# A change to a kernel

A Trainium2 kernel in raw Bass. Each change is traced through the code before it is run; then its result is given, and at the end why.

## The inputs

From the reference program:

~~~python
D_MODEL = 1024
BATCH = 1
SEQ = 512
DEPTH = 2
N_MIXERS = 2
N_SSD_LAYERS = (DEPTH + 1) // 2
N_HGRN_LAYERS = DEPTH // 2
SSD_EXPAND = 2
SSD_D_INNER = SSD_EXPAND * D_MODEL
SSD_HEAD_DIM = 64
SSD_N_HEADS = SSD_D_INNER // SSD_HEAD_DIM
SSD_N_GROUPS = 4
SSD_HEADS_PER_GROUP = SSD_N_HEADS // SSD_N_GROUPS
SSD_D_STATE = 128
SSD_CONV_WIDTH = 4
SSD_CHUNK = 128
SSD_BC_DIM = SSD_N_GROUPS * SSD_D_STATE
SSD_CONV_DIM = SSD_D_INNER + 2 * SSD_BC_DIM
SSD_IN_DIM = SSD_D_INNER + SSD_CONV_DIM + SSD_N_HEADS
HGRN_EXPAND = 128
HGRN_N_HEADS = D_MODEL // HGRN_EXPAND
HGRN_HEAD_V = D_MODEL // HGRN_N_HEADS
HGRN_CHUNK = 64
HGRN_IN_DIM = 4 * D_MODEL
D_FF = 4 * D_MODEL
PLE_DIM = 256
DEEPNORM_ALPHA = (2.0 * DEPTH) ** 0.25
DEEPNORM_BETA = (8.0 * DEPTH) ** -0.25
LN_EPS = 1e-5
RMS_EPS = 1e-5
DEPTH_2 = 1
N_MEM = 256
MIX_WIDTH = D_MODEL
MEM_HEADS = 4
MEM_WIDTH = MIX_WIDTH // 4
MEM_HEAD_DIM = MEM_WIDTH // MEM_HEADS
MAIN_WIDTH = MIX_WIDTH - MEM_WIDTH
MLA_HEADS = 12
def setup_inputs(seed=0):
    out = dict(first_inputs(seed))
    for name, value in second_inputs(seed + 1).items():
        if name != "x":
            out[name + "_2"] = value
    return out
def setup_inputs(seed=0):
    import zlib
    import numpy as np
    out = dict(_drawn_inputs(seed))
    spreads = {}
    factors = {'ssd_conv_b': 6.378,
     'ssd_d': 8.0,
     'ssd_norm_w': 8.0,
     'hgrn_norm_w': 8.0,
     'norm_g_l0_2': 8.0,
     'q_norm_g_l0_2': 8.0,
     'kv_norm_g_l0_2': 8.0,
     'mem_norm_g_l0_2': 8.0,
     'final_norm_g_2': 2.785}
    for name, (base, spread) in spreads.items():
        noise = np.random.default_rng([zlib.crc32(name.encode()), seed]).standard_normal(out[name].shape)
        drawn = base * np.exp(spread * noise) if base else spread * noise
        out[name] = __import__('jax').numpy.asarray(drawn.astype(out[name].dtype))
    for name, factor in factors.items():
        out[name] = (out[name] * factor).astype(out[name].dtype)
    return out
~~~

## The kernel

This version passes the check below. Parts that the changes do not touch are left out, as marked.

~~~python
from contextlib import ExitStack
import numpy as np
import concourse.bass as bass
from concourse import mybir
ALU = mybir.AluOpType
ACT = mybir.ActivationFunctionType
AX = mybir.AxisListType
F32 = mybir.dt.float32
I32 = mybir.dt.int32
F32R = mybir.dt.float32r
ds = bass.ds
P = 128
T = 512
NT = T // P
D = 1024
KD = D // P
HALF = 512
NHALF = D // HALF
DEPTH = 2
ALPHA = (2.0 * DEPTH) ** 0.25
LN_EPS = 1e-5
# ... lines 22 to 27 stand in the diff
KP = PLE // P
S_IN = 2 * D
S_HEADS, S_P, S_GROUPS, S_N = 32, 64, 4, 128
S_HPG = S_HEADS // S_GROUPS
S_Z, S_X, S_B = 0, S_IN, 2 * S_IN
S_C = S_B + S_GROUPS * S_N
S_DT = S_C + S_GROUPS * S_N
DT_ROW = P - S_HEADS
SPLITS = {"bc": 0, "x01": 4, "x23": 8, "z": 12}
GROUP_SPLITS = 20
KS = S_IN // P
CONV_BLOCKS = 24
TAPS = 4
H_HEADS = 8
LEVELS = 7
NMEM = 256
MT = NMEM // P
Q_LORA, KV_LORA, ROPE = 384, 256, 32
HR = ROPE // 2
NOPE, V_HEAD = 64, 64
QK = NOPE + ROPE
A_HEADS, M_HEADS, M_HEAD = 12, 4, 64
MEM_W = 256
KQ, KKV = Q_LORA // P, KV_LORA // P
A_SCALE = 1.0 / float(np.sqrt(QK))
M_SCALE = 1.0 / float(np.sqrt(M_HEAD))
O_KV, O_QM, O_GATE = Q_LORA, Q_LORA + KV_LORA + ROPE, Q_LORA + KV_LORA + ROPE + MEM_W
C_ID, C_TRI, C_ONE, C_MASK = 0, P, 2 * P, 3 * P
C_FREQ = C_MASK + (LEVELS + 1) * P
C_ALL = C_FREQ + HR
A_CW, A_CB, A_ROWS = 0, TAPS * CONV_BLOCKS, (TAPS + 1) * CONV_BLOCKS
B_G, B_B, B_SN, B_NG, B_MG, B_QG, B_KG, B_HG = 0, 32, 64, 80, 88, 96, 99, 101
B_ROWS = 102
QUARTERS = 4
MLP_UNITS = ("up0", "up1", "down0", "down1")
TWO_PI = 2.0 * np.pi
PI_A = 6.28125
PI_B = float(np.float32(TWO_PI - PI_A))
PI_C = float(TWO_PI - PI_A - PI_B)
MAGIC = 1.5 * 2.0 ** 23
PI_CAP = 3.1415925
def shape_constants():
    c = np.zeros((P, C_ALL), np.float32)
    r = np.arange(P)
    c[:, C_ID:C_ID + P] = np.eye(P)
    c[:, C_TRI:C_TRI + P] = r[:, None] <= r[None, :]
    c[:, C_ONE:C_ONE + P] = 1.0
    for n in range(LEVELS):
        h = 64 >> n
        s, l = r[:, None], r[None, :]
        c[:, C_MASK + n * P:C_MASK + (n + 1) * P] = (s // (2 * h) == l // (2 * h)) & (s % (2 * h) < h) & (l % (2 * h) >= h)
# ... lines 79 to 84 stand in the diff
        self.table = {}
    def stage(self, stage, uses, turns=1):
        per = [0] * 8
        for name, b in uses:
            self.table[stage, name] = (b, self.before[b] + per[b], b)
            per[b] += 1
        for name, b in uses:
            bank, first, _ = self.table[stage, name]
            self.table[stage, name] = (bank, first, per[bank])
        for b in range(8):
            self.before[b] += per[b] * turns
    def at(self, stage, name, i=0):
        bank, first, per = self.table[stage, name]
        return bank, first + i * per
def first_and_last(k, n):
    return {"start": k == 0, "stop": k == n - 1}
def build(nc, x, p, cst, par_a, par_b, w_ssd, w_dt, dt_bias, a_log, d_skip, w_ssd_out, w_hgrn, w_hgrn_out,
          ln_g, ln_b, w_mlp1, w_mlp2, w_gate, w_proj, mem, pos, w_mla, w_uq, w_ukv, w_mem, w_mla_out, fin_g, out):
    with ExitStack() as ctx:
        def sb(name, shape, dt=F32):
            return ctx.enter_context(nc.sbuf_tensor(name, shape, dt))
        def sem(name):
            return ctx.enter_context(nc.semaphore(name))
        col_a = sb("col_a", [P, A_ROWS])
        posi = sb("posi", [P, NT])
        st6 = sb("st6", [P, NT, 2, 6])
        mv = sb("mv", [P, NT, 2])
        ms = sb("ms", [P, NT, 3])
        slots = [sb(f"slot{s}", [P, 4096]) for s in range(2)]
        slots_base = nc.sbuf_base - 2 * 4 * 4096
        res = sb("res", [P, NT, D])
        res_base = nc.sbuf_base - 4 * NT * D
        rn = sb("rn", [P, NT, D])
        fT = sb("fT", [P, KD, T])
        fT_base = nc.sbuf_base - 4 * KD * T
        gb = sb("gb", [P, 2, D])
# ... lines 121 to 128 stand in the diff
        psum = ctx.enter_context(nc.psum_tensor("psum", [P, 8, HALF], F32))
        tri = con[:, C_TRI:C_TRI + P]
        ones = con[:, C_ONE:C_ONE + P]
        at = [0]
# ... lines 133 to 139 stand in the diff
            if len(shape) == 3:
                v = v.rearrange("p (a b c) -> p a b c", a=shape[0], b=shape[1])
            return v
        xdt = carve(NT, HALF)
        xw = carve(NT, HALF)
        xr = carve(NT, HALF)
        zs = carve(NT, HALF)
        prev = carve(NT - 1, HALF)
        yT_b = carve(KD, T)
        yT_a = carve(KD, T)
        assert at[0] == 17920
        ring_first = at[0]
        at[0] += 3 * KD * 256
        cv = carve(3, T)
        BT = carve(T)
        assert at[0] == 26112
        CT = carve(T)
        Btok = carve(NT, P)
        CBm = carve(NT, P)
        ybuf = carve(HALF)
        yoff = carve(HALF)
        small = carve(5, S_HEADS)
        dbias, aneg, dskip, dtmp, _ = [small[:, n, :] for n in range(5)]
        dt_all = carve(NT, S_HEADS)
        da_twice = carve(NT, 2 * S_HEADS)
        da = da_twice[:, :, 0:S_HEADS]
        acs = carve(NT, S_HEADS)
        tot = carve(NT, S_HEADS)
        decay_end = carve(NT, S_HEADS)
        ecs = carve(NT, S_HEADS)
        edec = carve(NT, S_HEADS)
        ssq = carve(S_GROUPS, NT)
        srs = carve(2, S_GROUPS, NT)
        sp1, sp2 = [zs[:, 1, n * P:(n + 1) * P].rearrange("p (t h) -> p t h", t=NT) for n in range(2)]
        wdt = xw[:].rearrange("p t d -> p (t d)")[:, KD * P:KD * P + KD * S_HEADS].rearrange("p (k n) -> p k n", k=KD)
# ... lines 175 to 187 stand in the diff
        bc_lo = over("bc_lo", gb_base, KD, 256)
        x_lo, z_lo = over("x_lo", slots_base, KD, HALF), over("z_lo", slots_base + 4 * 4096, KD, HALF)
        rings = [part(f"ring{n}", ring_first + n * KD * 256, KD, 256) for n in range(3)]
        z_his = [part(f"z_hi{n}", ring_first + n * KD * 256, KD, HALF) for n in range(2)]
        yT_hi = [over("yT_hi_a", fT_base, KD, T), part("yT_hi_b", 0, KD, T)]
        yT_lo = [part("yT_lo_a", 13824, KD, T), part("yT_lo_b", 9728, KD, T)]
        sums_parts, picks = over("sums_parts", pT_base, T), over("picks", pT_base + 4 * T, S_HEADS)
        wdt_hi, wdt_lo = part("wdt_hi", xdt_first, KD, P), part("wdt_lo", xw_first, KD, P)
        def ssd_parts(g, unit):
            if unit == "z":
                return z_his[g % 2], z_lo
            first = {"bc": 2 * (g % 2), "x01": 1, "x23": 2 - 2 * (g % 2)}[unit]
            return rings[first], (bc_lo if unit == "bc" else x_lo[:, :, 0:256] if unit == "x01" else x_lo[:, :, 256:512])
        def ssd_split(g, unit, n):
            return g * GROUP_SPLITS + SPLITS[unit] + n + 1
# ... lines 203 to 212 stand in the diff
        f_k = carve(2, T)
        f_b = carve(2, T)
        f_v = carve(2, NT, P)
        f_g = carve(2, NT, P)
        kend = carve(T)
        assert at[0] <= 5632
        at[0] = 9728
        f_t = carve(2, T)
        dif = carve(2, T)
        lev = carve(2, T)
        scT = carve(2, T)
        assert at[0] <= 13824
        oT = rn[:].rearrange("p t d -> p (t d)").rearrange("p (h l) -> p h l", h=H_HEADS)
        o_hi, o_lo = part("o_hi", 5632, H_HEADS, T), part("o_lo", 13824, H_HEADS, T)
        ktok = fT[:, 0, :].rearrange("p (c l) -> p c l", c=NT)
        qe = fT[:, 1, :]
        o_s = fT[:, 2, :].rearrange("p (c l) -> p c l", c=NT)
        junk_h = fT[:, 3, :].rearrange("p (c l) -> p c l", c=NT)
        state = fT[:, 4, 0:(NT - 1) * P].rearrange("p (c l) -> p c l", c=NT - 1)
        elast = fT[:, 5, 0:NT]
        hsq = fT[:, 6, 0:2 * NT].rearrange("p (a c) -> p a c", a=2)
        at[0] = 0
        q_tok = carve(NT, A_HEADS * QK)
        k_tok = carve(NT, A_HEADS * QK)
        v_tok = carve(NT, A_HEADS * V_HEAD)
        branch = carve(NT, D)
        assert at[0] == 16384
        prob = carve(2, T)
        assert at[0] <= 17920
        at[0] = 17920
        qT_hi, qT_lo = part("qT_hi", 17920, 2, T), over("qT_lo", gb_base + 4 * D, 2, T)
        kT_hi, kT_lo = part("kT_hi", 18944, 2, T), part("kT_lo", 19968, 2, T)
        at[0] = 20992
        probT = carve(2, T)
        heads_flat = pT[:].rearrange("p a b l -> p (a b l)")
        hq, hk = [heads_flat[:, n * 2 * NT * QK:(n + 1) * 2 * NT * QK].rearrange("p (a t q) -> p a t q", a=2, t=NT) for n in range(2)]
        assert at[0] <= 22016
        at[0] = 26112
        kmT = carve(2, NMEM)
        v_mem = carve(MT, MEM_W)
        qmT = carve(2, T)
        krope = carve(NT, ROPE)
        cosn = carve(NT, HR)
        sinn = carve(NT, HR)
        ang = carve(NT, HR)
        turns = carve(NT, HR)
        posf = carve(NT)
        rstat = carve(2, NT, 12)
        rt = carve(4, A_HEADS * HR)
        smx = carve(2, 4, NT)
        at[0] = 0
        ckv_n = carve(NT, KV_LORA)
        cq_n = carve(NT, Q_LORA)
        m_hi = over("m_hi", fT_base, KD, T)
        cqT_hi, cqT_lo = over("cqT_hi", pT_base, KQ, T), over("cqT_lo", gb_base, KQ, T)
        ckvT_hi, ckvT_lo = over("ckvT_hi", fT_base, KKV, T), over("ckvT_lo", fT_base + 4 * KKV * T, KKV, T)
        uq_hi, uq_lo = part("uq_hi", 4608, KQ, A_HEADS * QK), part("uq_lo", 8064, KQ, A_HEADS * QK)
# ... lines 270 to 277 stand in the diff
        blocks_begun = sem("blocks_begun")
        high_made = sem("high_made")
        low_made = sem("low_made")
        input_high = sem("input_high")
        input_low = sem("input_low")
        bank_full = [sem(f"bank_full{b}") for b in range(8)]
        bank_free = [sem(f"bank_free{b}") for b in range(8)]
        con_in = sem("con_in")
        x_in = [sem(f"x_in{t}") for t in range(NT)]
        p_in = sem("p_in")
        par_in = sem("par_in")
        gb_in = sem("gb_in")
        var_ready = sem("var_ready")
        root_ready = sem("root_ready")
        norm_ready = sem("norm_ready")
        res_ready = sem("res_ready")
        ssd_small_in = sem("ssd_small_in")
        bc_in = sem("bc_in")
        out_done = sem("out_done")
        named = {}
        def sig(name):
            if name not in named:
                named[name] = sem(name)
            return named[name]
        banks = Banks()
        banks.stage("start", [("par", 6), ("par_b", 7)] + [(("x", t, h), 2 + (2 * t + h) % 4) for t in range(NT) for h in range(2)])
        banks.stage("dt", [("dt", 4), ("dtt", 5), ("acs", 6), ("tot", 7), ("acsT", 4)])
        for g in range(S_GROUPS):
            last = g == S_GROUPS - 1
            banks.stage(f"ssd{g}", [("B", 0), ("C", 1), (("x", 0), 2), (("acs", 0), 4), (("acs", 1), 5)]
                        + [(("yt", c), (6, 7, 0, 1)[c]) for c in range(NT) if g] + [(("x", 1), 3), (("acs", 2), 6), (("acs", 3), 7),
                           (("x", 2), 0), ("CB", 4), ("BT", 5), (("xt", 0), 6), (("x", 3), 1), (("acs", 4), 7),
                           (("xt", 1), 5), (("acs", 5), 4), (("z", 0), 2), (("xt", 2), 6), (("acs", 6), 7), (("z", 1), 3),
                           (("xt", 3), 4), (("acs", 7), 5), (("z", 2), 0), (("z", 3), 1), (("st", 0), 6), (("st", 1), 7),
                           (("st", 2), 4), (("yd", 0), 5), (("yd", 1), 6), (("yo", 1), 7), (("yd", 2), 2), (("yo", 2), 4),
                           (("yd", 3), 3), (("yo", 3), 0 if last else 1)])
        def norm_banks(stage, first=4):
            banks.stage(stage, [((t, h), first + (2 * t + h) % 4) for t in range(NT) for h in range(2)])
        def mlp_banks(i):
            banks.stage(f"mlp{i}", [((kind, m), 4 * (u % 2) + m) for u, kind in enumerate(MLP_UNITS) for m in range(4)], QUARTERS)
            norm_banks(f"norm{i}1", 0)
        def gate_banks(i):
            banks.stage(f"gate{i}", [((h, t), (4, 0)[h] + t) for h in range(NHALF) for t in range(NT)])
        def proj_banks(stage, tiles, order):
            banks.stage(stage, [((h, t), order[(NHALF * t + h) % 4]) for t in tiles for h in range(NHALF)])
        banks.stage("ssd_out", [((0, t), b) for t, b in enumerate((1, 5, 6, 7))] + [(("yt", c), (4, 2, 3, 0)[c]) for c in range(NT)]
                    + [((1, t), b) for t, b in enumerate((0, 2, 3, 1))])
        banks.stage("p_turn", [(("p", i, k), 4 + 2 * i + k) for i in range(DEPTH) for k in range(KP)])
        norm_banks("norm00")
        proj_banks("proj0", range(NT), (0, 2, 3, 1))
        mlp_banks(0)
        gate_banks(0)
        norm_banks("turn0")
        banks.stage("hgrn", [(n, b) for n, b in (("q", 0), ("f", 1), ("vg0", 2), ("vg1", 3))]
                    + [(("lev", n), 4 + n % 2) for n in range(LEVELS + 1)]
                    + [("kt", 6), (("st", 0), 7), (("st", 1), 6), (("st", 2), 7), ("o", 6), ("ot", 7)], H_HEADS)
        proj_banks("proj1", range(2), (0, 1, 0, 1))
        banks.stage("hgrn_out", [((h, t), (0, 4)[h] + t) for h in range(NHALF) for t in range(NT)])
        norm_banks("norm10", 0)
        proj_banks("proj1b", range(2, NT), (4, 5, 6, 7))
        mlp_banks(1)
        gate_banks(1)
        banks.stage("memT", [((m, h), 4 + 2 * m + h) for m in range(MT) for h in range(2)])
        norm_banks("norm_mla")
        banks.stage("memkv", [(("k", c), c) for c in range(2)] + [(("v", m), 2 + m) for m in range(MT)])
        banks.stage("cq", [(t, t) for t in range(NT)])
        banks.stage("ckv", [(t, 4 + t) for t in range(NT)])
        banks.stage("qm", [(c, c) for c in range(2)])
        banks.stage("loraq", [(t, 2 + t % 2) for t in range(NT)])
        banks.stage("mgate", [((h, t), (4, 0)[h] + t) for h in range(NHALF) for t in range(NT)])
        banks.stage("lorakv", [(t, 4 + t) for t in range(NT)])
        banks.stage("uq", [((n, t), t) for n in range(3) for t in range(NT)])
        banks.stage("first_scores", [(("next_s", t), t) for t in range(NT)])
        banks.stage("ukv", [((n, t), 5 if n else 4 + t) for n in range(3) for t in range(NT)])
        def head_banks(name=lambda *n: n, turns=True, scores=True):
            return [(name("next_s", t), t) for t in range(NT) if scores] + ([(name("qt"), 5), (name("kt"), 4)] if turns else []) \
                + [(name("pt", t), 6 + t % 2) for t in range(NT)] + [(name("o"), 4)]
        for h in range(M_HEADS):
            banks.stage(f"mem{h}", head_banks(turns=h >= 2))
        banks.stage("heads", [u for par in range(2) for u in head_banks(lambda *n, par=par: (par,) + n)], A_HEADS // 2 - 1)
# ... lines 358 to 384 left out
        def wait_taken(eng, stage, name, i=0):
            b, n = banks.at(stage, name, i)
            eng.wait_ge(bank_free[b], n + 1)
        def wait_full(eng, stage, name, i=0):
            b, n = banks.at(stage, name, i)
            eng.wait_ge(bank_full[b], n + 1)
            return b
        def wait_filled_before(eng, stage, name, i=0):
            b, n = banks.at(stage, name, i)
# ... lines 394 to 399 left out
        def _(sp):
# ... lines 401 to 460 left out
            for h in range(NHALF):
                for n in range(2):
                    load((P, KD, HALF), rows_cols(w_ssd_out, n * D, h * HALF, HALF), "ssd_out", 2 * h + n)
                    if h == 0 and n == 1:
                        sp.wait_ge(sig("y_normed"), NT * S_GROUPS)
                        for j in range(DEPTH):
                            sp.dma_start(s_p[j], p[j].rearrange("(t p) n -> p t n", p=P)).then_inc(p_in, 16)
# ... lines 468 to 471 left out
            def load_mlp(i):
                def up(j, n, q):
                    load((P, KD, HALF), rows_cols(w_mlp1[i], 0, (q + j) * (2 * HALF) + n * HALF, HALF), f"mlp{i}", 4 * j + n, q, 4)
                def down(h, q):
                    load((P, KD, HALF), rows_cols(w_mlp2[i], q * D, h * HALF, HALF), f"mlp{i}", 2 + h, q, 4)
# ... lines 477 to 488 left out
            def load_proj(stage, i):
                s, done = slot_free(stage)
                dst = s[:, 0:KP * D].rearrange("p (k n) -> p k n", k=KP)
# ... lines 492 to 498 left out
            def load_head(n, i, per):
                s, done = slot_free("hgrn", n, i, per)
                for c in range(4):
                    first = c * D + n * P + (i * (2 * P) if per else 0)
                    sp.dma_start(as_k(s)[:, :, c * P:(c + 1) * P],
                                 wh[:, :, ds(first, P) if per else slice(first, first + P)]).then_inc(done, 16)
# ... lines 505 to 517 left out
            sp.dma_start(mem_tok, mem.rearrange("(t p) n -> p t n", p=P)).then_inc(sig("mem_in"), 16)
# ... lines 519 to 540 left out
        def _(pe):
            def claim(stage, name, i=0):
                b, n = banks.at(stage, name, i)
# ... lines 544 to 569 left out
            def passes(out, still, moving, first, last):
                for n_pass, (a, m_) in enumerate(((still[0], moving[0]), (still[0], moving[1]), (still[1], moving[0]))):
                    m = pe.matmul(out, a, m_, start=first and n_pass == 0, stop=last and n_pass == 2)
# ... lines 573 to 719 left out
            def turn_p():
                pe.wait_ge(p_in, 16 * DEPTH)
                for i in range(DEPTH):
                    for k in range(KP):
                        b = claim("p_turn", ("p", i, k))
                        for t in range(NT):
                            m = turn(b, t * P, s_p[i][:, t, k * P:(k + 1) * P])
# ... lines 727 to 734 left out
            def times_parts(stage, n, operands, use, i=0, per=0, cs=range(4), begins=True, ends=True, ready=None,
                            cols=None, opens=True, closes=True, ks=range(KD), width=HALF):
                first = (part0[stage] + n) * KD
                bank = {}
                for k in ks:
                    if begins:
                        pe.wait_ge(low_made, first + (k + 1) + i * (per * KD))
                    if ready:
                        ready(k)
                    for c in cs:
                        if k == ks[0]:
                            bank[c] = claim(*use(c)) if k == 0 and opens and (cols is None or begins) else banks.at(*use(c))[0]
# ... lines 747 to 769 left out
            def proj(stage, i, js, begins):
                landed(pe, stage)
                w = slot_of(stage)[:, 0:KP * D].rearrange("p (k n) -> p k n", k=KP)
                for j in js:
                    t, h = j // NHALF, j % NHALF
                    b = claim(stage, (h, t))
                    for k in range(KP):
                        m = pe.matmul(psum[:, b, :], pT[:, i, k, t * P:(t + 1) * P], w[:, k, h * HALF:(h + 1) * HALF],
# ... lines 778 to 816 left out
            def gate_tile(i, h, t):
# ... lines 818 to 820 left out
                first = (part0[f"gate{i}"] + h) * KD
                b = claim(f"gate{i}", (h, 0))
                for n_pass, (f_part, w_part) in enumerate(((f_hi, w_hi), (f_lo, w_hi), (f_hi, w_lo))):
                    for k in range(KD):
                        if n_pass == 0:
                            pe.wait_ge(high_made, first + (k + 1))
                        if n_pass == 2:
                            pe.wait_ge(low_made, first + (k + 1))
# ... lines 829 to 845 left out
            def first_projection(n, tokens):
                if tokens.start == 0:
                    pe.wait_ge(sig("cols_low"), n + 1)
                b = claim("hgrn", "qf"[n], 0) if tokens.start == 0 else banks.at("hgrn", "qf"[n])[0]
# ... lines 850 to 890 left out
            def hgrn_project(par, i, n, tts=range(2)):
# ... lines 892 to 907 left out
                else:
                    b = claim("hgrn", f"vg{n - 2}", h) if tts[0] == 0 else banks.at("hgrn", f"vg{n - 2}")[0]
# ... lines 910 to 942 left out
            def hgrn_core(par, i, first=False, last=False):
# ... lines 944 to 959 left out
                else:
# ... lines 961 to 965 left out
                    if not first:
# ... lines 967 to 1000 left out
            hgrn_core(0, 0, first=True)
# ... lines 1002 to 1012 left out
            def mem_turn(m_):
                pe.wait_ge(sig("mem_normed"), m_ + 1)
                for h in range(2):
                    b = claim("memT", (m_, h))
                    for c in range(4):
                        m = turn(b, c * P, mem_tok[:, m_, (4 * h + c) * P:(4 * h + c + 1) * P])
# ... lines 1019 to 1030 left out
            for m_ in range(MT):
                for h in range(2):
                    wait_taken(pe, "memT", (m_, h))
            landed(pe, "mem")
            w = as_k(slot_of("mem"))
            for c in range(2):
                b = claim("memkv", ("k", c))
                for k in range(KD):
                    m = pe.matmul(psum[:, b, 0:NMEM], w[:, k, c * P:(c + 1) * P], memT[:, k, :], **first_and_last(k, KD))
# ... lines 1040 to 1043 left out
            for m_ in range(MT):
                b = claim("memkv", ("v", m_))
                for k in range(KD):
                    m = pe.matmul(psum[:, b, 0:MEM_W], memT[:, k, m_ * P:(m_ + 1) * P], w[:, k, MEM_W:2 * MEM_W],
# ... lines 1048 to 1092 left out
            def mem_scores(h, t, b):
                r0 = M_HEAD * (h % 2)
                return pe.matmul(psum[:, b, 0:NMEM], qmT[r0:r0 + M_HEAD, h // 2, t * P:(t + 1) * P],
# ... lines 1096 to 1107 left out
            def weigh(stage, name, i, nk, values, next_scores=None, turn_next=None, before=None, beside=None):
                for t in range(NT + 1):
# ... lines 1110 to 1124 left out
                    if t > 0:
                        wait_taken(pe, stage, name("pt", t - 1), i)
                        b = claim(stage, name("o"), i) if t == 1 else banks.at(stage, name("o"))[0]
# ... lines 1128 to 1147 left out
            for h in range(M_HEADS):
                stage = f"mem{h}"
                weigh(stage, lambda *n: n, 0, MT, lambda c: v_mem[:, c, h * M_HEAD:(h + 1) * M_HEAD],
# ... lines 1151 to 1171 left out
            def mla_out(h, t, ks):
                tokens = slice(t * P, (t + 1) * P)
                b = claim("mla_out", (h, t)) if ks[0] == out_slices[0] else banks.at("mla_out", (h, t))[0]
# ... lines 1175 to 1218 left out
        def _(act):
# ... lines 1220 to 1464 left out
            def mlp(i):
                stage = f"mlp{i}"
                def quarter(q, last=False):
                    for n in range(2):
                        done = KF * i + 4 * n
                        def relu(c):
# ... lines 1471 to 1473 left out
                            act.activation(sq[:, c % 3, :], psum[:, b, :], ACT.Relu).then_inc(bank_free[b], 1)
                        def high(c):
                            act.wait_ge(sig("squared"), done + (c + 1) + q * KD)
                            act.copy(hid_hi[:, 4 * n + c, :], sq[:, c % 3, :]).then_inc(sig("hidden_high"), 1)
# ... lines 1478 to 1493 left out
            def gated(i, h, t):
                b = full(f"gate{i}", (h, t))
                act.activation(sg[:, t, h * HALF:(h + 1) * HALF], psum[:, b, :], ACT.Sigmoid).then_inc(bank_free[b], 1)
            def first_gate(i):
                if i:
                    for m_ in range(MT):
# ... lines 1500 to 1505 left out
            for i in range(DEPTH):
                for k in range(KP):
                    b = full("p_turn", ("p", i, k))
                    act.copy(pT[:, i, k, :], psum[:, b, :]).then_inc(bank_free[b], 1)
# ... lines 1510 to 1606 left out
            def hgrn_head(par, i, first=False, splits=True):
                h = 2 * i + par
                if not first:
# ... lines 1610 to 1612 left out
                if not first:
# ... lines 1614 to 1618 left out
                if not first:
# ... lines 1620 to 1635 left out
            hgrn_head(0, 0, first=True)
# ... lines 1637 to 1646 left out
            def mem_turned(m_):
                b = full("memT", (m_, 0))
                for c in range(4):
                    m = act.mul(memT[:, c, m_ * P:(m_ + 1) * P], psum[:, b, c * P:(c + 1) * P], col_b[:, B_MG + c:B_MG + c + 1])
# ... lines 1651 to 1678 left out
            for c in range(2):
                b = full("memkv", ("k", c))
                act.copy(kmT[:, c, :], psum[:, b, 0:NMEM]).then_inc(bank_free[b], 1)
            mla_high(2)
            for m_ in range(MT):
# ... lines 1684 to 1794 left out
            of_mem, of_main = (NMEM, M_SCALE), (T, A_SCALE)
# ... lines 1796 to 1820 left out
        def _(dve):
# ... lines 1822 to 1837 left out
            for t in range(NT):
# ... lines 1839 to 1842 left out
                for h in range(2):
                    b = banks.at("start", ("x", t, h))[0]
# ... lines 1845 to 1910 left out
            def ssd_group(g):
                stage = f"ssd{g}"
                def taps(n, name, blk):
                    dve.wait_ge(sig("conv_begun"), g * 6 + (n + 1))
                    b = banks.at(stage, name)[0]
                    for back in range(1, TAPS):
                        at_ = blk + A_CW + (3 - back) * CONV_BLOCKS
                        m = dve.scalar_tensor_tensor(cv[:, n % 3, back:T], psum[:, b, 0:T - back], col_a[:, at_:at_ + 1],
# ... lines 1919 to 2016 left out
            for c in range(NT):
                b = banks.at("ssd_out", ("yt", c))[0]
# ... lines 2019 to 2052 left out
            def split_low(stage, n=0, i=0, per=0, ks=range(KD)):
                first = (part0[stage] + n) * KD
                for k in ks:
                    dve.wait_ge(high_made, first + (k + 1) + i * (per * KD))
# ... lines 2057 to 2103 left out
            def mlp(i):
                stage = f"mlp{i}"
                def hidden(n, q):
                    def low(c):
                        dve.wait_ge(sig("hidden_high"), (KF * i + 4 * n + c + 1) + q * KD)
                        dve.tensor_tensor(hid_lo[:, 4 * n + c, :], sq[:, c % 3, :], hid_hi[:, 4 * n + c, :].bitcast(F32),
                                          ALU.subtract).then_inc(sig("hidden_low"), 1)
                    for c in range(4):
# ... lines 2112 to 2114 left out
                        a = sq[:, c % 3, :]
# ... lines 2116 to 2157 left out
                if i:
                    dve.wait_ge(sig("mem_in"), 16)
                    for m_ in range(MT):
                        stats(mem_tok[:, m_, :], m_, EPS, False).then_inc(sig("mem_ms"), 1)
# ... lines 2162 to 2165 left out
                if i:
                    for m_ in range(MT):
# ... lines 2168 to 2170 left out
                        dve.tensor_scalar(mem_tok[:, m_, :], mem_tok[:, m_, :], ms[:, m_, 2:3], None, ALU.mult)\
# ... lines 2172 to 2174 left out
            def half_gate(i, h, t):
# ... lines 2176 to 2178 left out
                dve.tensor_tensor(sg[:, t, cols], sg[:, t, cols], pp(i, t)[:, cols], ALU.mult)
                dve.drain()
                dve.tensor_tensor(res[:, t, cols], res[:, t, cols], sg[:, t, cols], ALU.add)\
# ... lines 2182 to 2195 left out
            def turn_low(t, h):
                turned[0] += 1
                dve.wait_ge(sig("turn_high"), turned[0])
                b = banks.at("turn0", (t, h))[0]
# ... lines 2200 to 2222 left out
            def head_gates(par, h):
                dve.wait_ge(sig("ln_ready"), h + 1)
                b = banks.at("hgrn", "f")[0]
# ... lines 2226 to 2254 left out
            def head_out(par, h):
# ... lines 2256 to 2258 left out
                b = banks.at("hgrn", "o")[0]
# ... lines 2260 to 2276 left out
            def head_core(par, h, first=False, splits=True, last=False):
# ... lines 2278 to 2280 left out
                if not first and not last:
# ... lines 2282 to 2330 left out
            head_core(0, 0, first=True)
# ... lines 2332 to 2343 left out
            def mem_turned(m_):
                b = full("memT", (m_, 1))
                for c in range(4, 8):
                    m = dve.tensor_scalar(memT[:, c, m_ * P:(m_ + 1) * P], psum[:, b, (c - 4) * P:(c - 3) * P],
                                          col_b[:, B_MG + c:B_MG + c + 1], None, ALU.mult)
                m.then_inc(bank_free[b], 1)
            def mla_low(t):
                for h in range(2):
                    dve.wait_ge(sig("mla_high"), 2 * t + h + 1)
                    b = banks.at("norm_mla", (t, h))[0]
# ... lines 2354 to 2361 left out
            for t in range(NT):
                half_stats(res[:, t, :], t, 0)
                second_gate(1, t)
                if t < MT:
# ... lines 2366 to 2400 left out
            def rotate(x1, x2, y1, y2, cos, sin, width):
                shape = list(x1.shape)
                tmp = [rt[:, n, 0:width] if len(shape) == 2 else rt[:, n, 0:width].rearrange("p (h d) -> p h d", d=HR)
# ... lines 2404 to 2427 left out
            def lora_low(stage, hi, lo, nk, t):
                dve.wait_ge(sig(f"{stage}_high"), t + 1)
                b = banks.at(stage, t)[0]
# ... lines 2431 to 2484 left out
            def softmax(stage, name, i, nth, par, width, nxt, turns, col, beside=None):
# ... lines 2486 to 2492 left out
                def head_low(which, nth_high, hi, lo):
                    b = banks.at(stage, name(which), i)[0]
# ... lines 2495 to 2514 left out
            of_mem, of_main = (NMEM, M_SCALE), (T, A_SCALE)
# ... lines 2516 to 2523 left out
            def branch_low(k):
                dve.wait_ge(sig("branch_high"), out_slices.index(k) + 1)
                b = banks.at("branchT", k)[0]
# ... lines 2527 to 2534 left out
            for h in range(M_HEADS):
                c0 = A_HEADS * V_HEAD + h * V_HEAD
                softmax(f"mem{h}", lambda *n: n, 0, h, h % 2, NMEM, of_mem if h + 1 < M_HEADS else of_main, h >= 2,
                        slice(c0, c0 + V_HEAD), beside_mem(h))
            def two_heads(i, beside=None):
                for par in range(2):
                    first = i * (2 * V_HEAD) + par * V_HEAD
                    softmax("heads", lambda *n, par=par: (par,) + n, i, 2 * i + (par + M_HEADS), par, T, of_main, True,
                            slice(first, first + V_HEAD) if isinstance(first, int) else ds(first, V_HEAD),
# ... lines 2544 to 2657 left out
def kernel(**inputs):
    import concourse.bacc as bacc
    from concourse.bass_utils import run_bass_kernel_spmd
    a = {k: np.asarray(v) for k, v in inputs.items()}
    conv = np.concatenate([a["ssd_conv_w"].reshape(-1, P), a["ssd_conv_b"].reshape(-1, P)])
    par_b = np.concatenate([a[k].reshape(-1, P) for k in
# ... lines 2664 to 2674 left out
    data = {k: np.ascontiguousarray(v) for k, v in data.items()}
    nc = bacc.Bacc("TRN2", target_bir_lowering=False, num_devices=1, dynamic_dma_scratch_size=4096)
    args = {k: nc.dram_tensor(f"in_{k}", v.shape, mybir.dt.from_np(v.dtype), kind="ExternalInput").ap() for k, v in data.items()}
    out = nc.dram_tensor("out_rows", (T, D), F32, kind="ExternalOutput").ap()
    build(nc, **args, out=out)
    r = run_bass_kernel_spmd(nc, [{f"in_{k}": v for k, v in data.items()}], core_ids=[0])
    return r.results[0]["out_rows"].reshape(1, T, D)
~~~

## The check

Each version is built for the chip and then run in the instruction-level simulator with its race detector on. The run must end, and the outputs must be finite and agree with the reference within bounds. A version can fail by a data race, a semaphore race, a deadlock, NaN or inf, wrong values, a read of memory that it has not written, or a refusal by the build. The simulator fills memory that was never written with NaN and refuses most reads of bytes that still belong to an earlier tile.

## Change 1, to the kernel above

~~~diff
--- before.py
+++ after.py
@@ -22,6 +22,8 @@
 RMS_EPS = 1e-5
 EPS = 1e-6
 ARENA = 29920
+GUARDS = ((5632, 0), (9728, 8), (13824, 12), (17920, 12), (22016, 14), (26112, 14))
+ARENA_WORDS = ARENA + GUARDS[-1][1]
 DFF = 4 * D
 KF = DFF // P
 PLE = 256
@@ -79,6 +81,8 @@
     c[:, C_MASK + LEVELS * P:C_MASK + (LEVELS + 1) * P] = np.eye(P)
     c[:, C_FREQ:] = (1.0 / (10000.0 ** (np.arange(0, ROPE, 2, dtype=np.float32) / np.float32(ROPE)))).astype(np.float32)
     return c
+def placed(word):
+    return word + max([guard for first, guard in GUARDS if first <= word], default=0)
 class Banks:
     def __init__(self):
         self.before = [0] * 8
@@ -121,8 +125,8 @@
         gb_base = nc.sbuf_base - 4 * 2 * D
         pT = sb("pT", [P, DEPTH, KP, T])
         pT_base = nc.sbuf_base - 4 * DEPTH * KP * T
-        arena = sb("arena", [P, ARENA])
-        arena_base = nc.sbuf_base - 4 * ARENA
+        arena = sb("arena", [P, ARENA_WORDS])
+        arena_base = nc.sbuf_base - 4 * ARENA_WORDS
         con = sb("con", [P, C_ALL])
         col_b = sb("col_b", [P, B_ROWS])
         eps_h = sb("eps_h", [P, 1])
@@ -133,7 +137,7 @@
         def carve(*shape):
             n = int(np.prod(shape))
             assert at[0] + n <= ARENA, (at[0], n)
-            v = arena[:, at[0]:at[0] + n]
+            v = arena[:, placed(at[0]):placed(at[0]) + n]
             at[0] += n
             if len(shape) == 2:
                 v = v.rearrange("p (a b) -> p a b", a=shape[0])
@@ -175,13 +179,13 @@
         xdt_first, xw_first = 0, 2048
         dtT = zs[:, 0, :]
         s_par = prev[:, 0, 0:2 * P].rearrange("p (a n) -> p a n", a=2)
-        s_p = [arena[:, 26112 + i * NT * PLE:26112 + (i + 1) * NT * PLE].rearrange("p (t n) -> p t n", t=NT)
+        s_p = [arena[:, placed(26112) + i * NT * PLE:placed(26112) + (i + 1) * NT * PLE].rearrange("p (t n) -> p t n", t=NT)
                for i in range(DEPTH)]
         Mh = rn[:].rearrange("p t d -> p (t d)").rearrange("p (j l) -> p j l", j=S_HPG)
         bc_w = gb[:].rearrange("p a b -> p (a b)").rearrange("p (k n) -> p k n", k=KD)
         x_rows = rn
         def part(name, first, *shape):
-            return nc.alloc_sbuf_tensor_at(name, [P, *shape], F32R, offset=arena_base + 4 * first)
+            return nc.alloc_sbuf_tensor_at(name, [P, *shape], F32R, offset=arena_base + 4 * placed(first))
         def over(name, base, *shape):
             return nc.alloc_sbuf_tensor_at(name, [P, *shape], F32R, offset=base)
         in_hi, in_lo = over("in_hi", fT_base, KD, T), over("in_lo", res_base, KD, T)
@@ -203,10 +207,10 @@
         f_hi, f_lo = part("f_hi", 5632, KD, T), part("f_lo", 13824, KD, T)
         w_hi, w_lo = part("w_hi", 17920, KD, HALF), part("w_lo", 22016, KD, HALF)
         hid_hi, hid_lo = part("hid_hi", 0, KD, T), part("hid_lo", 9728, KD, T)
-        sq = arena[:, 4096:4096 + 3 * T].rearrange("p (a l) -> p a l", a=3)
-        sg = arena[:, 9728:9728 + 4096].rearrange("p (t d) -> p t d", t=NT)
+        sq = arena[:, placed(4096):placed(4096) + 3 * T].rearrange("p (a l) -> p a l", a=3)
+        sg = arena[:, placed(9728):placed(9728) + 4096].rearrange("p (t d) -> p t d", t=NT)
         def pp(i, t):
-            return pT[:, i, :, :].rearrange("p k l -> p (k l)") if t == NT - 1 else arena[:, 26112 + t * D:26112 + (t + 1) * D]
+            return pT[:, i, :, :].rearrange("p k l -> p (k l)") if t == NT - 1 else arena[:, placed(26112) + t * D:placed(26112) + (t + 1) * D]
         first_hi, first_lo = over("first_hi", fT_base, KD, HALF), z_lo
         at[0] = 0
         f_q = carve(2, T)
@@ -270,8 +274,8 @@
         ukv_hi, ukv_lo = part("ukv_hi", 17920, KKV, A_HEADS * 2 * NOPE), part("ukv_lo", 22016, KKV, A_HEADS * 2 * NOPE)
         out_his = [part("out_hi0", 22016, KD, HALF), part("out_hi1", 16384, KD, HALF)]
         branch_lo = part("branch_lo", 0, KD, T)
-        mem_tok = arena[:, 0:MT * D].rearrange("p (a b) -> p a b", a=MT)
-        memT = arena[:, MT * D:MT * D + KD * NMEM].rearrange("p (a b) -> p a b", a=KD)
+        mem_tok = arena[:, placed(0):placed(0) + MT * D].rearrange("p (a b) -> p a b", a=MT)
+        memT = arena[:, placed(MT * D):placed(MT * D) + KD * NMEM].rearrange("p (a b) -> p a b", a=KD)
         gate = rn
         units_landed = [sem(f"units_landed{s}") for s in range(2)]
         units_begun = sem("units_begun")
~~~

### Trace

1. The hunks, in order.
 - Hunk 1 adds `GUARDS` and `ARENA_WORDS = 29920 + 14 = 29934`.
 - Hunk 2 adds `placed(word)`, a step function.
 - Hunk 3 grows `arena` and recomputes `arena_base`.
 - Hunk 4 places each `carve` view at `placed(at[0])`.
 - Hunk 5 does the same for `s_p` and for `part`, the F32R aliases.
 - Hunk 6 moves `sq`, `sg` and `pp`.
 - Hunk 7 moves `mem_tok` and `memT`. No semaphore, PSUM bank, view shape or instruction changes.

2. `placed` by hand. Words 0 to 5631 add 0, words 5632 to 9727 add 8, words 9728 to 22015 add 12, and words from 22016 up add 14. The entries at 13824, 17920 and 26112 repeat the previous amount, so real jumps stand only at 5632, 9728 and 22016. The highest view ends at logical 29904, hence physical 29918, within `ARENA_WORDS`. The `assert at[0] + n <= ARENA` still counts logical words, and the layout asserts such as `at[0] == 17920` see unchanged values.

3. Does the growth fit? In bytes per partition: `col_a` 480, `posi` 16, `st6` 192, `mv` 32, `ms` 48, slots 32768, `res`, `rn` and `fT` 3 * 16384 = 49152, `gb` 8192, `pT` 8192, `arena` 4 * 29934 = 119736, `con` 4 * 1424 = 5696, `col_b` 408, `eps_h` 4. The total is 224916. The Trainium skill's SBUF page gives 224 KiB = 229376 active; with `dynamic_dma_scratch_size=4096` the remainder is 225280. The slack is 364 bytes. Rounding each tensor up to 32 bytes adds about 76, giving 224992, which also fits.

4. Can two views that were disjoint now overlap? Take A = [a, a+n) and B starting at b >= a+n. A ends physically at `placed(a)+n`, and `placed` never decreases, so `placed(b) = b + g(b) >= a + n + g(a)`. They stay disjoint. Overlap can only shift inside pairs that already aliased. The pairs to check are those where one view straddles a jump, because its tail keeps the smaller shift.

5. Views straddling 5632.
 - `xr` is 4096 to 6144, physically the same; its successor `zs` starts at 6152.
 - `k_tok` is 4608 to 9216 and `uq_hi` is 4608 to 8064, both unshifted; they remain aligned with each other.
 - `f_hi` is at 5640 + 512j. `uq_hi` k=1 (5760 to 6912) met `f_hi` j=0,1,2 before and still does (j=0 ends 6152, j=2 starts 6664). k=2 (6912 to 8064) met j=2,3,4 and still does (j=4 starts 7688).
 - `xr` t=3 (5632 to 6144) met `f_hi` j=0 and still meets only that (5640 to 6152).
 No slice gains a partner here.

6. Views straddling 9728.
 - `uq_lo` starts at `placed(8064)` = 8072. Its slices are 8072, 9224 and 10376, ending 11528. Against `f_hi` at 5640 + 512j all shift by 8, so partners are kept.
 - `v_tok` starts at 9224 and ends 12296; `branch` starts at 12300. `v_tok` and `uq_lo` share shift 8.
 - `k_tok` t=3 is 8064 to 9216 and `uq_lo` k=0 is 8072 to 9224: the same pair as before.
 - `v_tok` t=2 is 10760 to 11528, while `sg` t=0 is 9740 to 10764. That is a new four-word overlap. `sg` belongs to `gate{i}`, and its use is `half_gate`, feeding `res`. `v_tok` needs `ukv` results, which come after `norm_mla` of that `res`, since the stages run `gate1`, `norm_mla`, `ckv`, `ukv`. The dataflow through `res` covers the whole tile, so this closes.
 - `prev` ends at 9728 exactly, physically 9736, before 9740.

7. Views straddling 22016. `z_his[1]` starts at logical 19968, physically 19980, and ends 24076. `rings[2]` starts at 22030. The splits are 512 words each, as `SPLITS` gives four for a 256-wide unit and eight for `z`. Ring split n is at 22030 + 512n, and `z` split 4+n is at 22028 + 512n. Ring split n now also touches the first two words of `z` split 5+n. Is that a race? In g=1 `z` follows `bc` in ring 2. `z` split 5 touches the last two words of ring split 0, which is the earlier, already released side. In g=2 `x23` returns to ring 2 after `z` of g=1, and the extra reach is to a later `z` split. The banks `(("z",0),2)` to `(("z",2),0)` are placed apart in the stage, with other units between them. That fits a projection that reads every k for each c, and so a release after the whole of `z`. The releasing waits are in lines left out. g=2 also runs `bc` and `x01` first. No failure is shown.

8. The same 2-word skew meets `w_lo`, at 22030 + 512k, against `z_hi1` of g=3. `w_hi` at 17932 + 512k is aligned with `z_hi1`, since 17932 + 2048 = 19980. The `ssd_out` low splits follow the high splits of their stage. The wait that frees the `z` parts is left out, so nothing is concluded beyond step 7.

9. Remaining aliases. `f_q` to `kend` end at 5632; `o_hi` is 5640 to 9736; `f_t` to `scT` fill 9740 to 13836; `o_lo` starts at 13836. `hid_hi` is 0 to 4096 and `sq` is 4096 to 5632. `w_lo` ends at 26126, exactly where `pp(i, 0)` and `s_p[0]` begin. `out_hi1` is 16396 to 20492. `mem_tok` and `memT` lie in 0 to 4096, shift 0. `yT_lo_b` and `yT_b` both start at 9740; `wdt_hi` and `wdt_lo` are below 4096. Names that share bytes on purpose move together.

10. Do `part` and `carve` share an origin? `arena_base = nc.sbuf_base - 4 * ARENA_WORDS`. This is right if `nc.sbuf_base` is the exact end of `arena`. The old size 119680 is 32 * 3740; the new 119736 is 24 bytes past a multiple of 32. If the allocator rounded the end up to 32 bytes, every `part` view would sit two words high, and `w_lo` would reach 26128, into `pp(i, 0)`. The printed code does not settle this: `ms` has 48 bytes, but no base is taken immediately after it. The Trainium skill does not say how the builder rounds. This is an open risk, not a finding.

11. Operand legality. All shifts are whole fp32 words, and the SBUF page asks only for a start at a multiple of the element size. Shifts of 8, 12 and 14 words are multiples of 8 bytes. VectorE modes for 4-byte data do not depend on the start, so values are unaffected.

12. Weighing. Disjointness is preserved by a monotone map, the last word fits, and the space sum closes. The riskiest new access is a ring 2 write over `z_his[1]`, skewed by two words; the spacing of the `z` units and g=2's `bc` and `x01` before `x23` speak for its safety. The next risk is the rounding behind `arena_base`. The forecast is a pass; should it fail, a race between an F32R alias and its neighbour is the likeliest form.

Verdict before the run: it passes the check (chance of passing: 66 in 100).

### Result

The version was refused by the build.

~~~text
AssertionError: SBUF tensor ring0_54 offset=175056 not aligned to 32
  line 2683, in kernel: build(nc, **args, out=out)
  line 194, in build: rings = [part(f"ring{n}", ring_first + n * KD * 256, KD, 256) for n in range(3)]
  line 188, in part: return nc.alloc_sbuf_tensor_at(name, [P, *shape], F32R, offset=arena_base + 4 * placed(first))
~~~

## Trying a fix

The message refuses `ring0`, made by `part` at 17920: its offset 175056 must divide by 32. `placed(17920)` adds the 12 of the entry `(17920, 12)`, so 4 * 17932 = 71728 bytes lie above `arena_base`, which is 103328 = 32 * 3229. The guard's 48 bytes leave 175056 sixteen past a multiple of 32. The `GUARDS` line of change 1 sets this off. The 14 at 22016 (56 bytes) would next stop `w_lo`, and the 12 at 13824 `yT_lo_a`. Every printed logical start of a `part` divides by 8, so with `part` as it is, each guard that shifts one needs a multiple of 8 words. Rounding 12 and 14 up to 16 mends all entries in one place. A 24 at 22016 would keep a separate step there, but would skew `rings[2]` against `z_his[1]`.

~~~diff
--- before.py
+++ after.py
@@ -23,5 +23,5 @@
 EPS = 1e-6
 ARENA = 29920
-GUARDS = ((5632, 0), (9728, 8), (13824, 12), (17920, 12), (22016, 14), (26112, 14))
+GUARDS = ((5632, 0), (9728, 8), (13824, 16), (17920, 16), (22016, 16), (26112, 16))
 ARENA_WORDS = ARENA + GUARDS[-1][1]
 DFF = 4 * D
~~~

All shifts become 0, 32 or 64 bytes, so every `part` offset stays aligned. `ARENA_WORDS` becomes 29936, or 119744 bytes, the size to which 119736 rounds up, so `con` starts no higher than before. `z_his[1]` and `rings[2]` now share one shift. The remaining risks are `uq_lo` and `v_tok` across 9728 and `branch` across 13824, which reach earlier aliases skewed by eight words. Their earlier users belong to earlier stages, so a pass is likely. Chance of passing: 80 in 100.

The patched version passed the check.

The run confirms that the build accepts these offsets and that the check passes; the patched version was not run on a chip. It cures the fault, but gives up the separate two-word step at 22016. "would next stop `w_lo`" is false: `rings[2]`, also at 22016, is made earlier. "Their earlier users belong to earlier stages" rests partly on left-out lines; the pass shows only that no race was reported.

## Why change 1 failed

As `part` calls `nc.alloc_sbuf_tensor_at` here, the builder takes only multiples of 32 as the `offset`; the rule comes from the message. Before the change the `part` starts were whole multiples of eight words above an aligned base, and `ARENA` = 29920 is one too. The `carve` views are slices of `arena` and pass no offset, so the rule does not reach them.

On a chip. The build refuses this version, so no program exists and nothing reaches a chip.

The trace in hindsight. Step 11 went wrong: "the SBUF page asks only for a start at a multiple of the element size". That rule is about operand access. The builder's own rule for a tensor placed by `offset=` was never asked about, although step 1 had listed `part`. Taking 4 * 12 = 48 and 4 * 14 = 56 modulo 32 would have exposed it to anyone who knows the builder's rule.

Step 2 was also wrong about `placed`. By `GUARDS`, words below 9728 add 0, words 9728 to 13823 add 8, words 13824 to 22015 add 12, and words from 22016 up add 14, so the jumps stand at 9728, 13824 and 22016. The shifted addresses that steps 5, 6 and 9 give between logical words 5632 and 13824 are wrong with it: among them, `f_hi` starts at 5632, `zs` at 6144, `uq_lo` at 8064, `v_tok` at 9216, and `sg` and `yT_lo_b` at 9736. The new overlap of `v_tok` t=2 with `sg` t=0 is eight words, not four. With the jump at 13824 missed, `branch`, which crosses it, was not examined against the aliases above. Step 9's "Names that share bytes on purpose move together" is false as well: `rings[2]` moves by 14 words and `z_his[1]`, which shares its bytes, by 12, as step 7 had found. The shift of 12 at 17920, on which the refusal turns, was right.

Step 10 used 32-byte rounding, but only for the end of `arena`. Its open risk is closed: a base of 103328 is a multiple of 32, whereas a rounded-up end would leave it 8 past one. The patched version's 119744 bytes are a multiple of 32, so the question does not arise there.

Step 3's sum of 224916 is right, but the 76 bytes it adds are too few. The tensors before `arena` total 99072, and with 4096 of scratch 103168, assuming the scratch lies first. The base is 160 higher, against the 32 that rounding those tensors up gives. In the version as changed 204 of the page's 229376 bytes would lie above the last tensor, or 160 with the tensors from `arena` on rounded up, so by that count the fit still holds. The patched version built as well.

To carry over. When a change shifts tensors placed with `alloc_sbuf_tensor_at(..., offset=...)`, compute each new byte offset modulo 32, because element alignment of the operand does not satisfy the builder's placement rule.
